# A change to a kernel

A Trainium2 kernel in Tile for eight cores. Each change is traced through the code before it is run; then its result is given, and at the end why.

## The inputs

From the reference program:

~~~python
D_MODEL = 1024
BATCH = 1
SEQ = 512
DEPTH = 2
N_MIXERS = 2
N_SSM_LAYERS = (DEPTH + 1) // 2
N_ATTN_LAYERS = DEPTH // 2
N_SUB = 3
D_FF = 2816
SSM_EXPAND = 2
D_INNER = SSM_EXPAND * D_MODEL
SSM_HEADDIM = 64
SSM_HEADS = D_INNER // SSM_HEADDIM
SSM_GROUPS = 4
SSM_STATE = 128
CONV_WIDTH = 3
CHUNK = 128
CONV_CH = D_INNER + 2 * SSM_GROUPS * SSM_STATE
SSM_IN = D_INNER + CONV_CH + 2 * SSM_HEADS
DA_HEADS = 8
DA_HEAD_DIM = 64
DA_V_DIM = 2 * DA_HEAD_DIM
DA_QK = DA_HEADS * 2 * DA_HEAD_DIM
DA_QKV = 2 * DA_QK + DA_HEADS * DA_V_DIM
Q_BLOCK = 128
ALPHA = (2 * DEPTH) ** 0.25
BETA = (8 * DEPTH) ** -0.25
LN_EPS = 1e-5
kernel_name = "hybrid_ssd_diffattn_macaron_deepnorm_adaln"
_drawn_inputs = setup_float32
def setup_float32(seed: int = 0) -> dict:
    key = jax.random.key(0)
    ks = jax.random.split(key, 24)
    f32 = jnp.float32
    nrm = lambda k, s, sc: jax.random.normal(k, s, f32) * sc
    NS, NA, H = N_SSM_LAYERS, N_ATTN_LAYERS, SSM_HEADS
    dt0 = jnp.exp(jax.random.uniform(ks[12], (NS, 2, H), f32) * (math.log(0.1) - math.log(0.001)) + math.log(0.001))
    return {
        "x": nrm(ks[0], (BATCH, SEQ, D_MODEL), 1.0),
        "c": nrm(ks[1], (BATCH, D_MODEL), 1.0),
        "ada_w": nrm(ks[2], (DEPTH, D_MODEL, N_SUB * 3 * D_MODEL), 0.1 * D_MODEL ** -0.5),
        "ada_b": nrm(ks[3], (DEPTH, N_SUB * 3 * D_MODEL), 0.01),
        "ln_g": 1.0 + nrm(ks[4], (DEPTH, N_SUB, D_MODEL), 0.01),
        "ln_b": nrm(ks[5], (DEPTH, N_SUB, D_MODEL), 0.01),
        "ffn_w_gate": nrm(ks[6], (DEPTH, 2, D_MODEL, D_FF), D_MODEL ** -0.5),
        "ffn_w_up": nrm(ks[7], (DEPTH, 2, D_MODEL, D_FF), D_MODEL ** -0.5),
        "ffn_w_down": nrm(ks[8], (DEPTH, 2, D_FF, D_MODEL), BETA * D_FF ** -0.5),
        "ssm_w_in": nrm(ks[9], (NS, D_MODEL, SSM_IN), D_MODEL ** -0.5),
        "ssm_conv_w": nrm(ks[10], (NS, CONV_WIDTH, CONV_CH), CONV_WIDTH ** -0.5),
        "ssm_conv_b": nrm(ks[11], (NS, CONV_CH), 0.01),
        "ssm_dt_bias": dt0 + jnp.log(-jnp.expm1(-dt0)),
        "ssm_a_log": jnp.log(jax.random.uniform(ks[13], (NS, 2, H), f32, 1.0, 16.0)),
        "ssm_d": 1.0 + nrm(ks[14], (NS, H), 0.01),
        "ssm_norm_g": 1.0 + nrm(ks[15], (NS, D_INNER), 0.01),
        "ssm_w_out": nrm(ks[16], (NS, D_INNER, D_MODEL), BETA * D_INNER ** -0.5),
        "attn_w_qkv": nrm(ks[17], (NA, D_MODEL, DA_QKV), D_MODEL ** -0.5),
        "attn_lambda": nrm(ks[18], (NA, 4, DA_HEAD_DIM), 0.1),
        "attn_subln_g": 1.0 + nrm(ks[19], (NA, DA_V_DIM), 0.01),
        "attn_w_out": nrm(ks[20], (NA, DA_HEADS * DA_V_DIM, D_MODEL), BETA * (DA_HEADS * DA_V_DIM) ** -0.5),
    }
def setup_float32(seed=0):
    import zlib
    import numpy as np
    out = dict(_drawn_inputs(seed))
    spreads = {}
    factors = {'ada_b': 4.031, 'ssm_conv_b': 8.0, 'ssm_d': 8.0, 'ssm_norm_g': 8.0, 'attn_subln_g': 8.0}
    for name, (base, spread) in spreads.items():
        noise = np.random.default_rng([zlib.crc32(name.encode()), seed]).standard_normal(out[name].shape)
        drawn = base * np.exp(spread * noise) if base else spread * noise
        out[name] = __import__('jax').numpy.asarray(drawn.astype(out[name].dtype))
    for name, factor in factors.items():
        out[name] = (out[name] * factor).astype(out[name].dtype)
    return out
def setup_inputs():
    return {k: jnp.asarray(v).astype(jnp.bfloat16) for k, v in setup_float32(0).items()}
~~~

## The kernel

This version passes the check below. Parts that the changes do not touch are left out, as marked.

~~~python
import math
import numpy as np
import ml_dtypes
from concourse import mybir
import concourse.bass as bass
BF = mybir.dt.bfloat16
F32 = mybir.dt.float32
ACT = mybir.ActivationFunctionType
ALU = mybir.AluOpType
AX = mybir.AxisListType
A8 = ("core_a", "core_b", "hbm")
GROUPS = [list(range(8))]
NSUB = 6
ALPHA = 4.0 ** 0.25
EPS = 1e-5
LAM_INIT = 0.8 - 0.6 * math.exp(-0.3)
def input_shard_spec():
    return {
        "c": (None, A8),
        "ada_w": (None, A8, None),
        "ffn_w_gate": (None, None, None, A8),
        "ffn_w_up": (None, None, None, A8),
# ... lines 23 to 30 left out
def kernel(tc, ins, outs):
    nc = tc.nc
    from contextlib import ExitStack
    with ExitStack() as es:
        ET = mybir.EngineType
        es.enter_context(tc.manual_schedule(engines={ET.PE, ET.Activation, ET.DVE, ET.Pool, ET.SP}))
        Kernel(tc, nc, ins, outs, es).build()
def weave(order, **gens):
    for name in order:
        next(gens[name], None)
    for g in gens.values():
        for _ in g:
            pass
class Kernel:
    def __init__(self, tc, nc, ins, outs, es):
        self.tc, self.nc, self.ins, self.outs = tc, nc, ins, outs
        self.const = es.enter_context(tc.sbuf_pool(name="const", bufs=1))
        self.wp = es.enter_context(tc.sbuf_pool(name="wp", bufs=1))
        self.ex = es.enter_context(tc.sbuf_pool(name="ex", bufs=1))
        self.wk = es.enter_context(tc.sbuf_pool(name="wk", bufs=1))
        self.sm = es.enter_context(tc.sbuf_pool(name="sm", bufs=4))
        self.ps = es.enter_context(tc.psum_pool(name="ps", bufs=1))
    def psum(self, tag, shape, dt=F32):
        return self.ps.tile(shape, dt, name="ps_" + tag, tag=tag, bufs={"mm": 3, "y": 3}.get(tag, 1))
    def ld(self, out, in_):
        ins = self.nc.sync.dma_start(out=out, in_=in_)
        if self.gate_ins is not None:
            info = mybir.DependencyInfo(mybir.DependencyClass.Sync, mybir.DependencyReason.DATA)
            self.tc.add_manual_dep(ins.ins, self.gate_ins.ins.name, info, reason="paced load")
        return ins
    def mark(self, ins):
        self.gate_ins = ins
    def next_loads(self, n):
        for _ in range(min(n, len(self.pend))):
            self.pend.pop(0)()
    def loads_first(self):
# ... lines 67 to 69 left out
        self.cT = const.tile([128, 1], BF, name="cT")
        ld(self.cT[:], ins["c"][:, :].rearrange("a p -> p a"))
        nc.scalar.preload_act_table_set("silu_and_others")
        self.aw = [wp.tile([128, 9216], BF, name="aw%d" % l, tag="aw") for l in range(2)]
        ld(self.aw[0][:, 0:2048], ins["ada_w"][0, :, 0:2048])
        self.xin = self.early.tile([128, 4, 1024], BF, name="xin")
# ... lines 76 to 83 left out
        self.cst = const.tile([128, 384], BF, name="cst")
        nc.scalar.dma_start(out=self.cst[:], in_=ctab[:, :])
        self.rows = [const.tile([128, 128], BF, name="rows%d" % r) for r in range(3)]
# ... lines 87 to 89 left out
        for l in range(2):
            for f in range(2):
                self.W[l, f] = (
                    wp.tile([128, 8, 352], BF, name="wg%d%d" % (l, f), tag="wg%d" % f),
                    wp.tile([128, 8, 352], BF, name="wu%d%d" % (l, f), tag="wu%d" % f),
                    wp.tile([128, 3, 1024], BF, name="wd%d%d" % (l, f), tag="wd%d" % f),
                )
    def load_ffn(self, l, f, part, ks=slice(0, 8)):
        ins, ld = self.ins, self.ld
        wg, wu, wd = self.W[l, f]
        if part < 2:
            w, n = ((wg, "ffn_w_gate"), (wu, "ffn_w_up"))[part]
            ld(w[:, ks], ins[n][l, f].rearrange("(k p) f -> p k f", p=128)[:, ks])
        else:
            ld(wd[:, 0:2, :], ins["ffn_w_down"][l, f, 0:256, :].rearrange("(k p) f -> p k f", p=128))
            ld(wd[0:96, 2, :], ins["ffn_w_down"][l, f, 256:352, :])
    def load_early(self):
        self.load_ffn(0, 0, 0, slice(0, 4))
    def load_aw(self, l, c0, c1):
        self.ld(self.aw[l][:, c0:c1], self.ins["ada_w"][l, :, c0:c1])
    def load_small(self, part):
        nc, ins, const, ld, pid = self.nc, self.ins, self.const, self.ld, self.pid
        R = self.rows[2]
# ... lines 113 to 127 left out
        else:
            self.dtb = const.tile([128, 8], BF, name="dtb")
            ld(self.dtb[:], ins["ssm_dt_bias"][0].flatten().partition_broadcast(128))
            self.alog = const.tile([128, 8], BF, name="alog")
            ld(self.alog[:], ins["ssm_a_log"][0].flatten().partition_broadcast(128))
            self.dsk = const.tile([128, 4], BF, name="dsk")
            ld(self.dsk[:], ins["ssm_d"][0].partition_broadcast(128))
            ld(self.rows[1][0:72, :], ins["ada_b"][1].rearrange("(b p) -> b p", p=128))
    def load_attn_small(self):
        nc, ins, const, ld, pid = self.nc, self.ins, self.const, self.ld, self.pid
        stab = nc.inline_tensor(np.array([[-(2.0 ** -(h + 1)) * 8.0] for h in range(8)], np.float32), name="stab")
        self.lamt = const.tile([128, 4, 64], BF, name="lamt")
        ld(self.lamt[:], ins["attn_lambda"][0].flatten().partition_broadcast(128).rearrange("p (a d) -> p a d", a=4))
        self.slope = const.tile([128, 1], F32, name="slope")
        ld(self.slope[:], stab[bass.ds(pid, 1), 0].partition_broadcast(128))
    def load_ssm(self):
# ... lines 144 to 147 left out
        self.wx = wp.tile([128, 8, 256], BF, name="wx")
        self.wz = wp.tile([128, 8, 256], BF, name="wz")
        self.wB = wp.tile([128, 8, 128], BF, name="wB")
        self.wC = wp.tile([128, 8, 128], BF, name="wC")
        self.wdt = wp.tile([128, 8, 64], BF, name="wdt")
        self.wso = wp.tile([128, 2, 1024], BF, name="wso")
# ... lines 154 to 160 left out
    def load_wso(self):
        self.ld(self.wso[:], self.ins["ssm_w_out"][0].rearrange("(k p) f -> p k f", p=128))
    def load_attn(self, part):
        wq, pid = self.ins["attn_w_qkv"], self.pid
        if part == 0:
            self.wqkv = [self.wp.tile([128, 8, 128], BF, name="wqkv%d" % j) for j in range(3)]
        if part < 3:
            self.ld(self.wqkv[part][:], wq[0, :, bass.ds(pid * 128 + 1024 * part, 128)].rearrange("(k p) f -> p k f", p=128))
        else:
            self.wao = self.wp.tile([128, 1024], BF, name="wao")
            self.ld(self.wao[:], self.ins["attn_w_out"][0])
    def consts(self):
        nc, const = self.nc, self.const
        self.ident = self.cst[:, 0:128]
        self.triF = self.cst[:, 128:256]
        self.triB = self.cst[:, 256:384]
        self.ones = const.tile([128, 128], BF, name="ones")
        nc.vector.memset(self.ones[:], 1.0)
        self.keep = const.tile([128, 512], BF, name="keep")
        nc.vector.memset(self.keep[:], 1.0)
        self.avg = const.tile([128, 128], BF, name="avg")
        nc.vector.memset(self.avg[:], 1.0 / 1024)
        self.chl = const.tile([128, 2], BF, name="chl")
        cf = const.tile([128, 1], F32, name="cf")
# ... lines 185 to 188 left out
        self.mods = [const.tile([128, 72], F32, name="mods%d" % l) for l in range(2)]
    def warm(self, n, tag="t"):
        p = self.psum(tag, [128, 512])
        for _ in range(n):
            self.nc.tensor.matmul(p[:], self.ones[:], self.keep[:], start=True, stop=True)
    def row_vec(self, r):
        nc = self.nc
        n = (72, 72, 115)[r]
        p = self.psum("t", [128, 128], BF)
        nc.tensor.transpose(p[:, 0:n], self.rows[r][0:n, :], self.cst[0:n, 0:n])
        v = self.const.tile([128, n], F32, name="vec%d" % r)
        nc.vector.tensor_copy(v[:], p[:, 0:n])
        self.vec[r] = v
    def ada(self, l, b0, b1, step=100, tag="t"):
# ... lines 203 to 209 left out
        part = self.const.tile([128, n], F32, name="part%d_%d" % (l, b0))
        self.last_part = nc.vector.tensor_reduce(out=part[:], in_=p[:, 0:n, :], axis=AX.X, op=ALU.add)
        allp = self.const.tile([128, 8, n], F32, name="allp%d_%d" % (l, b0))
        self.allgather(allp, part, "M")
        yield
        red = self.const.tile([128, n], F32, name="red%d_%d" % (l, b0))
        nc.vector.tensor_reduce(out=red[:], in_=allp[:].rearrange("p r b -> p b r"), axis=AX.X, op=ALU.add)
        nc.vector.tensor_tensor(out=self.mods[l][:, b0:b1], in0=red[:], in1=self.vec[l][:, b0:b1], op=ALU.add)
    def modvec(self, j, i):
        l, s = divmod(j, 3)
        return self.mods[l][:, (s * 3 + i) * 8 : (s * 3 + i + 1) * 8]
    def gate_vec(self, j):
        g = self.const.tile([128, 8], F32, name="gate%d" % j)
        f = 1.0 if j % 3 == 1 else 0.5
        self.nc.vector.tensor_scalar(out=g[:], in0=self.modvec(j, 2), scalar1=1.0, scalar2=f, op0=ALU.add, op1=ALU.mult)
        return g
    def ln_vecs(self, j):
# ... lines 227 to 231 left out
        s = const.tile([128, 8], F32, name="s%d" % j)
        t = const.tile([128, 8], F32, name="t%d" % j)
        m1 = const.tile([128, 8], F32, name="m1%d" % j)
        gA = const.tile([128, 8], F32, name="gA%d" % j)
        bA = const.tile([128, 8], F32, name="bA%d" % j)
# ... lines 237 to 244 left out
    def allgather(self, dst, src, stream):
        tc = self.tc
        with tc.collective(replica_groups=GROUPS, shared_outs=[dst[:]], sems=1, stream=stream) as cc:
            inc = cc.remote_dma_broadcast_einops(dst[:], src[:], remote_sem=cc.sems[0], repeat="R p f -> S p R f")
            cc.wait_inc(cc.sems[0], inc, acquire=[dst[:]])
    def alltoall(self, dst, src, stream):
        tc = self.tc
        with tc.collective(replica_groups=GROUPS, shared_outs=[dst[:]], sems=1, stream=stream) as cc:
            inc = cc.remote_dma_broadcast_einops(dst[:], src[:], remote_sem=cc.sems[0], rearrange="R p S f -> S p R f")
            cc.wait_inc(cc.sems[0], inc, acquire=[dst[:]])
    def first_input(self):
# ... lines 256 to 265 left out
        xown = self.early.tile([64, 1024], BF, name="xown")
# ... lines 267 to 271 left out
        u0 = self.early.tile([128, 8, 512], BF, name="u0")
        def flip(h, tag):
            banks = []
            for q in range(2):
                p = self.psum(tag, [128, 4, 256], BF)
                for k in range(4):
                    for cc in range(2):
                        nc.tensor.transpose(p[:, k, cc * 128 : (cc + 1) * 128], self.xin[:, 2 * h + cc, (4 * q + k) * 128 : (4 * q + k + 1) * 128], self.ident)
                banks.append(p)
            return banks
        def modulated(h, banks):
            for k in range(4):
                for q in range(2):
                    kk = 4 * q + k
                    o, i = u0[:, kk, h * 256 : (h + 1) * 256], banks[q][:, k, :]
                    if q and k:
                        nc.scalar.activation(o, i, ACT.Identity, bias=self.modvec(0, 0)[:, kk : kk + 1], scale=s[:, kk : kk + 1])
                    else:
                        nc.vector.tensor_scalar(out=o, in0=i, scalar1=s[:, kk : kk + 1], scalar2=self.modvec(0, 0)[:, kk : kk + 1], op0=ALU.mult, op1=ALU.add)
# ... lines 291 to 295 left out
        s = self.const.tile([128, 8], F32, name="s_in")
        nc.vector.tensor_scalar(out=s[:], in0=self.modvec(0, 1), scalar1=1.0, scalar2=None, op0=ALU.add)
        modulated(0, banks)
        def rest():
            modulated(1, flip(1, "y"))
            yield
            p = self.psum("t", [128, 8, 64], BF)
            for k in range(8):
                nc.tensor.transpose(p[:, k, :], xown[:, k * 128 : (k + 1) * 128], self.cst[0:64, 0:64])
            for h in range(2):
                xa = self.wk.tile([128, 8, 32], F32, name="xa%d" % h)
                nc.vector.tensor_scalar(out=xa[:], in0=p[:, :, 32 * h : 32 * h + 32], scalar1=ALPHA, scalar2=None, op0=ALU.mult)
                self.res[h] = xa
            yield
        self.res = [None, None]
        return [lambda k, h=h: u0[:, k, h * 256 : (h + 1) * 256] for h in range(2)], rest()
    def rsqrt(self, v, n):
        nc = self.nc
        I32 = mybir.dt.int32
        y = self.sm.tile([128, n], F32, name="rs_y%d" % n)
        t = self.sm.tile([128, n], F32, name="rs_t%d" % n)
# ... lines 317 to 326 left out
    def all_of(self, root):
        for y in root:
            pass
        return y
    def send(self, h, src):
        rec = self.ex.tile([128, 8, 256], BF, name="rec%d" % h)
        self.alltoall(rec, src, "AB"[h])
        self.rec[h] = rec
    def norm_half(self, j, h, vecs, peer=None):
# ... lines 336 to 341 left out
        zf = self.wk.tile([128, 8, 32], F32, name="zf%d" % h)
        nc.vector.tensor_tensor(out=flat(zf), in0=z[:], in1=flat(self.res[h]), op=ALU.add)
        zz = self.wk.tile([128, 2, 256], BF, name="zz%d" % h)
# ... lines 345 to 354 left out
        mean = self.sm.tile([128, 32], F32, name="mean")
        nc.vector.tensor_scalar(out=mean[:], in0=st[:, 0, :], scalar1=0.375, scalar2=None, op0=ALU.mult)
        m2 = self.sm.tile([128, 32], F32, name="m2")
        nc.vector.scalar_tensor_tensor(out=m2[:], in0=mean[:], scalar=64.0 / 9, in1=mean[:], op0=ALU.mult, op1=ALU.mult)
        var = self.sm.tile([128, 32], F32, name="var")
# ... lines 360 to 362 left out
        xc = self.wk.tile([128, 8, 32], F32, name="xc%d" % h)
        nc.vector.scalar_tensor_tensor(out=xc[:], in0=zf[:], scalar=0.375, in1=bt(mean[:]), op0=ALU.mult, op1=ALU.subtract)
        next(root)
        um = self.wk.tile([128, 8, 32], F32, name="um%d" % h)
        nc.vector.tensor_tensor(out=um[:], in0=xc[:], in1=bf(gA if last else s[:]), op=ALU.mult)
        other = iter(())
# ... lines 369 to 384 left out
        if not last:
            u = self.ex.tile([128, 256], BF, name="u%d" % h)
            nc.vector.tensor_tensor(out=u[:].rearrange("p (a b) -> p a b", a=8), in0=um[:], in1=bf(t[:]), op=ALU.add)
            xa = self.wk.tile([128, 8, 32], F32, name="xa%d" % h)
            uT = self.ex.tile([128, 8, 256], BF, name="uT%d" % h)
# ... lines 390 to 399 left out
    def finish(self, h, um, y, bias):
        nc, tc = self.nc, self.tc
        xb = self.wk.tile([128, 8, 32], BF, name="xb%d" % h)
        xo = self.wk.tile([32, 1024], BF, name="xout%d" % h)
# ... lines 404 to 417 left out
        xg = self.wp.tile([32, 2, 8, 512], BF, name="xg%d" % h, tag="aw")
# ... lines 419 to 425 left out
    def project_out(self, h, mats, gate, dve=(1, 3), loads=0, send=True):
        nc = self.nc
        src = self.ex.tile([128, 8, 256], BF, name="src%d" % h)
        M = len(mats)
        tags = ["y", "y", "mm" if M == 2 else "y", "mm"]
        banks = [self.psum(tags[fp], [128, 2, 256]) for fp in range(4 if M == 3 else 2)]
        def mms(p, fp, ns):
            for e in range(2):
                for n in ns:
                    lt, r = mats[n]
                    nc.tensor.matmul(p[:, e, :], lt(fp * 2 + e), r, start=e == 0 and n == 0, stop=n == M - 1, skip_group_check=True)
        if M == 3:
            for fp in range(4):
                mms(banks[fp], fp, (0, 1))
        g = gate()
        for fp in range(4):
            if fp == len(banks):
                banks.append(self.psum(tags[fp], [128, 2, 256]))
            p = banks[fp]
            mms(p, fp, (2,) if M == 3 else range(M))
            if fp in dve:
                o = src[:, :, fp * 64 : fp * 64 + 64].rearrange("p s (e t) -> p e s t", e=2)
                i = nc.vector.tensor_tensor(out=o, in0=p[:].rearrange("p e (s t) -> p e s t", t=32),
                                            in1=g[:, 2 * fp : 2 * fp + 2].unsqueeze(2).unsqueeze(3).to_broadcast([128, 2, 8, 32]), op=ALU.mult)
                if fp == 3 and loads:
                    self.mark(i)
            else:
                for e in range(2):
                    fb = fp * 2 + e
                    nc.scalar.activation(src[:, :, fb * 32 : (fb + 1) * 32], p[:, e, :].rearrange("p (s t) -> p s t", t=32), ACT.Copy, scale=g[:, fb : fb + 1])
            if fp == 3:
                self.src = src
                if send:
                    self.send(h, src)
                self.next_loads(loads)
            yield
    def ffn_half(self, j, h, gate):
# ... lines 463 to 465 left out
        hT = self.wk.tile([128, 3, 256], BF, name="hT%d" % h)
        u = self.u[h]
        N = (128, 128, 96)
        p = {}
        def mms(hb, e, ks=range(8)):
            n = N[hb]
            if e == 0 and ks[0] == 0:
                p[hb] = self.psum("mm", [128, 2, 256])
            w = (wg, wu)[e]
            for k in ks:
                nc.tensor.matmul(p[hb][:n, e, :], w[:, k, hb * 128 : hb * 128 + n], u(k), start=k == 0, stop=k == 7)
        def act(hb):
            n = N[hb]
            sg = self.wk.tile([128, 256], F32, name="sg", bufs=3)
            nc.scalar.activation(sg[:n], p[hb][:n, 0, :], ACT.Silu)
            nc.vector.tensor_tensor(out=hT[:n, hb, :], in0=sg[:n], in1=p[hb][:n, 1, :], op=ALU.mult)
# ... lines 482 to 504 left out
        yield from self.project_out(h, mats, gate, loads={(0, 1): 2, (2, 0): 3, (2, 1): 2, (3, 0): 2}.get((j, h), 0))
    def ssm_setup(self, part):
        nc, const = self.nc, self.const
        V = self.vec[2]
        pl = nc.gpsimd
        if part == 0:
            self.cdiag = const.tile([128, 4, 3, 128], BF, name="cdiag")
# ... lines 512 to 515 left out
        if part == 0:
            self.nw = const.tile([128, 2], F32, name="nw")
            pl.tensor_scalar(out=self.nw[:], in0=V[:, 96:98], scalar1=0.375, scalar2=None, op0=ALU.mult)
            self.dcol = const.tile([128, 2], F32, name="dcol")
# ... lines 520 to 522 left out
            self.id8 = const.tile([8, 8], F32, name="id8")
            pl.tensor_copy(self.id8[:], self.cst[0:8, 0:8])
            self.dtbf = const.tile([128, 8], F32, name="dtbf")
            pl.tensor_copy(self.dtbf[:], self.dtb[:])
            self.wdo = const.tile([128, 8, 2, 4], BF, name="wdo")
            pl.tensor_copy(self.wdo[:], self.wdt[:].rearrange("p k (d h) -> p k d h", d=2)[:, :, :, bass.ds(self.pid * 4, 4)])
        else:
            self.ddiag = const.tile([128, 2, 128], BF, name="ddiag")
            for b in range(2):
                nc.scalar.activation(self.ddiag[:, b, :], self.ident, ACT.Copy, scale=self.dcol[:, b : b + 1])
    def ssm_alloc(self):
        nc, mx = self.nc, self.mx
        self.S = S = {}
        S["raw"] = mx.tile([128, 4, 514], BF, name="raw")
        S["zs"] = mx.tile([128, 2, 512], BF, name="zs")
        S["xc"] = mx.tile([128, 4, 512], BF, name="xc")
        S["yz"] = mx.tile([128, 2, 512], F32, name="yz")
        S["sq"] = mx.tile([128, 2, 512], BF, name="sq")
        S["yn"] = mx.tile([128, 2, 512], BF, name="yn")
        S["Bt"] = mx.tile([128, 4, 128], BF, name="Bt")
        for n in ("dt", "ncs", "wdec", "dtot"):
            S[n] = [mx.tile([128, 2, 8], F32, name="%s%d" % (n, h)) for h in range(2)]
        for n in ("ah", "al"):
            S[n] = [mx.tile([128, 2, 8], BF, name="%s%d" % (n, h)) for h in range(2)]
# ... lines 547 to 549 left out
        self.Aneg = self.const.tile([128, 8], F32, name="Aneg")
# ... lines 551 to 554 left out
    def ssm_proj(self, h, w, b, out):
        for k in range(8):
            self.nc.tensor.matmul(out, w[:, k, b * 128 : (b + 1) * 128], self.u[h](k), start=k == 0, stop=k == 7)
    def ssm_dt(self, h):
        nc = self.nc
        u = self.u[h]
        pd = self.psum("mm", [8, 256])
        for k in range(8):
            nc.tensor.matmul(pd[:], self.wdo[:, k, :, :].rearrange("p d h -> p (d h)"), u(k), start=k == 0, stop=k == 7)
        dsb = self.mwk.tile([8, 256], F32, name="dsb")
        self.S["dsb", h] = dsb
        return nc.vector.tensor_copy(dsb[:], pd[:])
    def ssm_softplus(self, h, between=lambda: None):
        nc, S = self.nc, self.S
        dsb = S["dsb", h]
        pt = self.psum("t", [128, 2, 8])
        for cc in range(2):
            nc.tensor.transpose(pt[:, cc, :], dsb[:, cc * 128 : (cc + 1) * 128], self.id8[:])
        f32t = lambda n: self.mwk.tile([128, 2, 8], F32, name=n)
        dtr, ab, a = f32t("dtr"), f32t("ab"), f32t("a")
        bc8 = lambda v: v.unsqueeze(1).to_broadcast([128, 2, 8])
        dt, ah, al = S["dt"][h], S["ah"][h], S["al"][h]
        nc.vector.tensor_tensor(out=dtr[:], in0=pt[:], in1=bc8(self.dtbf[:]), op=ALU.add)
        nc.vector.scalar_tensor_tensor(out=ab[:], in0=dtr[:], scalar=-1.0, in1=dtr[:], op0=ALU.mult, op1=ALU.max)
        nc.scalar.activation(ab[:], ab[:], ACT.Exp, scale=-1.0)
        nc.scalar.activation(ab[:], ab[:], ACT.Ln, bias=1.0)
        between()
        nc.vector.scalar_tensor_tensor(out=dt[:], in0=dtr[:], scalar=0.0, in1=ab[:], op0=ALU.max, op1=ALU.add)
        nc.vector.tensor_tensor(out=a[:], in0=dt[:], in1=bc8(self.Aneg[:]), op=ALU.mult)
        nc.vector.tensor_copy(ah[:], a[:])
        nc.vector.tensor_tensor(out=al[:], in0=a[:], in1=ah[:], op=ALU.subtract)
    def ssm_cumsum(self, h):
        nc, S = self.nc, self.S
# ... lines 588 to 590 left out
        for d in range(2):
            o = cs[:, 0, :, 4 * d : 4 * d + 4]
            nc.tensor.matmul(o, tri[d], ah[:, :, 4 * d : 4 * d + 4], start=True, stop=False)
            nc.tensor.matmul(o, tri[d], al[:, :, 4 * d : 4 * d + 4], start=False, stop=True)
        nc.tensor.matmul(cs[:, 1], self.ones[:], ah[:], start=True, stop=False)
        nc.tensor.matmul(cs[:, 1], self.ones[:], al[:], start=False, stop=True)
        ncs, wdec, dtot = S["ncs"][h], S["wdec"][h], S["dtot"][h]
        nc.vector.tensor_scalar(out=ncs[:], in0=cs[:, 0], scalar1=-1.0, scalar2=None, op0=ALU.mult)
        nc.vector.tensor_tensor(out=wdec[:], in0=cs[:, 1], in1=ncs[:], op=ALU.add)
        nc.scalar.activation(wdec[:], wdec[:], ACT.Exp)
        nc.scalar.activation(dtot[:], cs[:, 1], ACT.Exp)
# ... lines 602 to 604 left out
    def ssm_masks(self, h, c2s=(0, 1)):
        nc, S = self.nc, self.S
        tri = (self.triF, self.triB)
        for c2 in c2s:
            m = [self.mwk.tile([128, 4, 128], BF, name="M%d" % d) if d else self.mx.tile([128, 4, 128], BF, name="M%d_%d" % (h, c2)) for d in range(2)]
            for d in range(2):
                i = nc.gpsimd.tensor_tensor(out=m[d][:], in0=tri[d].unsqueeze(1).to_broadcast([128, 4, 128]),
                                        in1=S["dt"][h][:, c2, 4 * d : 4 * d + 4].unsqueeze(2).to_broadcast([128, 4, 128]), op=ALU.mult)
            nc.gpsimd.tensor_tensor(out=m[0][:], in0=m[0][:], in1=m[1][:], op=ALU.add)
            S["M"][2 * h + c2] = m[0]
            if (h, c2) == (0, 0):
                self.mark(i)
                self.next_loads(7)
    def ssm_xbc(self, h, i, p):
        self.nc.scalar.copy(self.S["raw"][:, i : i + 2, 1 + h * 256 : 257 + h * 256], p[:])
    def ssm_conv(self, h, blocks=(2, 3, 0, 1)):
        nc, S = self.nc, self.S
        V = self.vec[2]
        lo, hi = ((0, 255), (255, 512))[h]
        for i in blocks:
            p = self.psum("mm", [128, 257])
            for jj in range(3):
                nc.tensor.matmul(p[:, 0 : hi - lo], self.cdiag[:, i, jj, :], S["raw"][:, i, lo + jj : hi + jj], start=jj == 0, stop=jj == 2)
            nc.scalar.activation(S["xc"][:, i, lo:hi], p[:, 0 : hi - lo], ACT.Silu, bias=V[:, 110 + i : 111 + i])
    def ssm_z_mm(self, h):
        pz = self.psum("mm", [128, 2, 256])
        for b in range(2):
            self.ssm_proj(h, self.wz, b, pz[:, b, :])
        return pz
    def ssm_z_act(self, h, pz):
        self.nc.scalar.activation(self.S["zs"][:, :, h * 256 : (h + 1) * 256], pz[:], ACT.Silu)
    def ssm_z(self, h):
        self.ssm_z_act(h, self.ssm_z_mm(h))
    def ssm_decay(self, cc, tag="mm"):
        nc, S = self.nc, self.S
        h, c2 = divmod(cc, 2)
        tri = (self.triF, self.triB)
        bc = []
        for d in range(2):
            p = self.psum(tag, [128, 4, 128])
            for hh in range(4):
                for n, v in enumerate((S["ah"][h], S["al"][h])):
                    nc.tensor.matmul(p[:, hh, :], v[:, c2, 4 * d + hh : 4 * d + hh + 1].to_broadcast([128, 128]), tri[d], start=n == 0, stop=n == 1)
            bc.append(p)
        S["bc", cc] = bc
    def ssm_t0(self, cc):
        S = self.S
        h, c2 = divmod(cc, 2)
        S[cc, "t1"] = t1 = self.mwk.tile([128, 4, 128], F32, name="t1")
        for hh in range(4):
            self.nc.scalar.activation(t1[:, hh, :], S["bc", cc][0][:, hh, :], ACT.Identity, bias=S["ncs"][h][:, c2, hh : hh + 1])
    def ssm_t1(self, cc):
        nc, S = self.nc, self.S
        h, c2 = divmod(cc, 2)
        bc, ncs = S["bc", cc], S["ncs"][h]
        if (cc, "t1") not in S:
            self.ssm_t0(cc)
        t1 = S[cc, "t1"]
        for hh in range(4):
            nc.vector.scalar_tensor_tensor(out=t1[:, hh, :], in0=bc[1][:, hh, :], scalar=ncs[:, c2, 4 + hh : 5 + hh], in1=t1[:, hh, :], op0=ALU.add, op1=ALU.min)
        S["t1", cc] = t1
    def ssm_exp(self, cc, parts=("ec", "E"), ds=(0, 1)):
        nc, S = self.nc, self.S
        if "ec" in parts:
            for d in ds:
                if (d, cc) in ((0, 0), (1, 3)):
                    continue
                ec = self.mx.tile([128, 4, 128], BF, name="ec%d_%d" % (d, cc))
                nc.scalar.activation(ec[:], S["bc", cc][d][:], ACT.Exp)
                S["ec"][d, cc] = ec
        if "E" in parts:
            E = self.mx.tile([128, 4, 128], BF, name="E%d" % cc)
            nc.scalar.activation(E[:], S["t1", cc][:], ACT.Exp)
            S["E"][cc] = E
    def ssm_em(self, cc):
        self.S["W"][cc] = self.S["E"][cc]
        self.nc.vector.tensor_tensor(out=self.S["E"][cc][:], in0=self.S["E"][cc][:], in1=self.S["M"][cc][:], op=ALU.mult)
    def ssm_tokens(self, cc):
        nc, S = self.nc, self.S
        sl = slice(cc * 128, (cc + 1) * 128)
        p = self.psum("mm", [128, 384], BF)
        for i in (2, 0, 1):
            nc.tensor.transpose(p[:, i * 128 : (i + 1) * 128], S["xc"][:, i, sl], self.ident)
        S["xt"][cc] = xt = self.mx.tile([128, 3, 128], BF, name="xt%d" % cc)
        if cc == 2:
            nc.vector.tensor_copy(xt[:].rearrange("p a b -> p (a b)"), p[:])
        else:
            nc.scalar.copy(xt[:].rearrange("p a b -> p (a b)"), p[:])
    def ssm_wdecs(self):
        nc, S = self.nc, self.S
        f = lambda t, cc: S[t][cc // 2][:, cc % 2, 0:4]
        b = lambda t, cc: S[t][cc // 2][:, cc % 2, 4:8]
        wv = S["wv"]
        wv.update({(0, 1, 2): f("wdec", 1), (0, 2, 3): f("wdec", 2),
                        (1, 3, 2): b("wdec", 3), (1, 2, 1): b("wdec", 2), (1, 1, 0): b("wdec", 1)})
        for d, cc, to in ((1, 3, 1), (1, 2, 0), (1, 3, 0), (0, 0, 2), (0, 1, 3), (0, 0, 3)):
            v = self.mx.tile([128, 4], F32, name="wv%d%d%d" % (d, cc, to))
            step = 1 if d == 0 else -1
            nc.gpsimd.tensor_tensor(out=v[:], in0=wv[d, cc, to - step], in1=(f if d == 0 else b)("dtot", to - step), op=ALU.mult)
            wv[d, cc, to] = v[:]
    def ssm_xw(self, d, cc, to, eng):
        S = self.S
        S["xw"][d, cc, to] = xw = self.mwk.tile([128, 4, 64], BF, name="xw%d%d%d" % (d, cc, to), bufs=1)
        eng.tensor_tensor(out=xw[:], in0=S["xt"][cc][:, 0:2, :].rearrange("p a (e d) -> p (a e) d", e=2),
                          in1=S["wv"][d, cc, to].unsqueeze(2).to_broadcast([128, 4, 64]), op=ALU.mult)
    def ssm_states(self, *targets):
        nc, S = self.nc, self.S
        n = len(targets)
        p = self.psum("z", [128, n, 256])
        for i, (d, to) in enumerate(targets):
            ccs = range(to) if d == 0 else range(3, to, -1)
            for cc in ccs:
                nc.tensor.matmul(p[:, i, :], S["xt"][cc][:, 2, :], S["xw"][d, cc, to][:].rearrange("p h d -> p (h d)"), start=cc == ccs[0], stop=cc == ccs[-1])
        hb = self.mx.tile([128, n, 256], BF, name="Hb%d%d" % targets[0])
        nc.scalar.copy(hb[:], p[:])
        for i, t in enumerate(targets):
            S["H"][t] = hb[:, i]
    def ssm_cb(self, cc):
        nc, S = self.nc, self.S
        sl = slice(cc * 128, (cc + 1) * 128)
        pcb = self.psum("t", [128, 128])
        nc.tensor.matmul(pcb[:], S["xc"][:, 2, sl], S["xc"][:, 3, sl], start=True, stop=True)
        S["cb", cc] = cb = self.mwk.tile([128, 128], BF, name="cb")
        nc.scalar.copy(cb[:], pcb[:])
    def ssm_mcb(self, cc):
        S = self.S
        self.nc.gpsimd.tensor_tensor(out=S["M"][cc][:], in0=S["M"][cc][:], in1=S["cb", cc][:].unsqueeze(1).to_broadcast([128, 4, 128]), op=ALU.mult)
    def ssm_w(self, cc):
        S = self.S
        S["W"][cc] = S["E"][cc]
        self.nc.vector.tensor_tensor(out=S["W"][cc][:], in0=S["E"][cc][:], in1=S["cb", cc][:].unsqueeze(1).to_broadcast([128, 4, 128]), op=ALU.mult)
    def ssm_ec(self, d, cc, eng):
        S = self.S
        ec = S["ec"][d, cc]
        eng.tensor_tensor(out=ec[:], in0=ec[:], in1=S["xc"][:, 3, cc * 128 : (cc + 1) * 128].unsqueeze(1).to_broadcast([128, 4, 128]), op=ALU.mult)
    def ssm_y(self, cc):
        nc, S = self.nc, self.S
        sl = slice(cc * 128, (cc + 1) * 128)
        y = self.psum("y", [128, 2, 128])
        for b in range(2):
            nc.tensor.matmul(y[:, b, :], self.ddiag[:, b, :], S["xc"][:, b, sl], start=b == 0, stop=False, skip_group_check=True)
        xt = S["xt"][cc][:, 0:2, :].rearrange("p a (e d) -> p (a e) d", e=2)
        for hh in range(4):
            o = y[64 * (hh % 2) : 64 * (hh % 2) + 64, hh // 2, :]
            ops = [(xt[:, hh, :], S["W"][cc][:, hh, :])]
            ops += [(S["H"][d, cc][:, 64 * hh : 64 * hh + 64], S["ec"][d, cc][:, hh, :]) for d in range(2) if (d, cc) in S["H"]]
            for n, (lt, r) in enumerate(ops):
                nc.tensor.matmul(o, lt, r, start=False, stop=n == len(ops) - 1, skip_group_check=True)
        nc.vector.tensor_tensor(out=S["yz"][:, :, sl], in0=y[:], in1=S["zs"][:, :, sl], op=ALU.mult)
        nc.scalar.activation(S["sq"][:, :, sl], S["yz"][:, :, sl], ACT.Square)
    def ssm_ssq(self, h):
        nc, S = self.nc, self.S
        pq = self.psum("mm", [128, 2])
        for c2 in range(2):
            cc = 2 * h + c2
            for b in range(2):
                nc.tensor.matmul(pq[:, c2 : c2 + 1], S["sq"][:, b, cc * 128 : (cc + 1) * 128], self.ones[:, 0:1], start=b == 0, stop=b == 1)
        ssq = self.mx.tile([128, 2], F32, name="ssq%d" % h)
        self.last = nc.vector.tensor_copy(ssq[:], pq[:])
        allq = self.mx.tile([128, 8, 2], F32, name="allq%d" % h)
        self.allgather(allq, ssq, "M")
        S["allq", h] = allq
    def ssm_rms_start(self, h):
        nc, S = self.nc, self.S
        allq = S["allq", h]
        q = self.mx.tile([128, 2], F32, name="q%d" % h)
        g0 = (self.pid // 2) * 2
        nc.vector.tensor_reduce(out=q[:], in_=allq[:, bass.ds(g0, 2), :].rearrange("p r c -> p c r"), axis=AX.X, op=ALU.add)
        nc.vector.tensor_scalar(out=q[:], in0=q[:], scalar1=1.0 / 512, scalar2=EPS, op0=ALU.mult, op1=ALU.add)
        return q
    def ssm_rms_rows(self, h, rq):
        nc, S = self.nc, self.S
        rh = self.mx.tile([128, 2], BF, name="rh%d" % h)
        rl = self.mx.tile([128, 2], BF, name="rl%d" % h)
        nc.vector.tensor_copy(rh[:], rq[:])
        nc.vector.tensor_tensor(out=rl[:], in0=rq[:], in1=rh[:], op=ALU.subtract)
        S["rb", h] = rb = self.psum("mm", [128, 2, 128])
        for c2 in range(2):
            for n, v in enumerate((rh, rl)):
                nc.tensor.matmul(rb[:, c2, :], v[:, c2 : c2 + 1].to_broadcast([128, 128]), self.ident, start=n == 0, stop=n == 1)
    def ssm_yn(self, h):
        nc, S = self.nc, self.S
        V = self.vec[2]
        hs = slice(h * 256, (h + 1) * 256)
        for b in range(2):
            nc.vector.scalar_tensor_tensor(out=S["yn"][:, b, hs], in0=S["yz"][:, b, hs], scalar=self.nw[:, b : b + 1],
                                           in1=S["rb", h][:].rearrange("p a b -> p (a b)"), op0=ALU.mult, op1=ALU.mult)
    def ssm_out(self, h, gate, dve):
        hs = slice(h * 256, (h + 1) * 256)
        mats = [(lambda fb, b=b: self.wso[:, b, fb * 128 : (fb + 1) * 128], self.S["yn"][:, b, hs]) for b in range(2)]
        return self.project_out(h, mats, gate, dve)
    def ssm(self):
        nc, S = self.nc, self.S
        V, G = nc.vector, nc.gpsimd
        EXP, SILU = "natural_log_exp_and_others", "silu_and_others"
        self.ssm_dt(0)
        yield
        p = self.psum("mm", [128, 2, 256])
        self.ssm_proj(0, self.wB, 0, p[:, 0, :])
        self.ssm_softplus(0)
# ... lines 805 to 807 left out
        yield
        p = self.psum("mm", [128, 2, 256])
        self.ssm_proj(0, self.wx, 0, p[:, 0, :])
        self.ssm_cumsum(0)
# ... lines 812 to 835 left out
        self.ssm_softplus(1, lambda: self.ssm_t1(1))
        p = self.psum("mm", [128, 2, 256])
        self.ssm_proj(1, self.wB, 0, p[:, 0, :])
        self.ssm_proj(1, self.wC, 0, p[:, 1, :])
# ... lines 840 to 842 left out
        self.ssm_xbc(1, 2, p)
        p = self.psum("mm", [128, 2, 256])
        self.ssm_proj(1, self.wx, 0, p[:, 0, :])
        self.ssm_proj(1, self.wx, 1, p[:, 1, :])
# ... lines 847 to 878 left out
        for d, cc, to in ((1, 3, 2), (0, 0, 2), (0, 1, 3), (0, 2, 3)):
# ... lines 880 to 917 left out
    def attn_setup(self):
        nc, const, wk = self.nc, self.const, self.wk
        lp = const.tile([128, 2, 64], F32, name="lp")
        lv = self.lamt[:].rearrange("p (a b) d -> p a b d", b=2)
        nc.vector.tensor_tensor(out=lp[:], in0=lv[:, :, 0, :], in1=lv[:, :, 1, :], op=ALU.mult)
        ls = const.tile([128, 2], F32, name="ls")
        nc.vector.tensor_reduce(out=ls[:], in_=lp[:], axis=AX.X, op=ALU.add)
        nc.scalar.activation(ls[:], ls[:], ACT.Exp)
        yield
        self.nlam = const.tile([128, 1], F32, name="nlam")
        nc.vector.tensor_scalar(out=self.nlam[:], in0=ls[:, 0:1], scalar1=LAM_INIT, scalar2=-1.0, op0=ALU.add, op1=ALU.mult)
        nc.vector.tensor_tensor(out=self.nlam[:], in0=self.nlam[:], in1=ls[:, 1:2], op=ALU.add)
        self.dist = const.tile([128, 896], F32, name="dist")
        nc.gpsimd.iota(self.dist[:], pattern=[[-1, 896]], base=384, channel_multiplier=1, allow_small_or_imprecise_dtypes=True)
        nc.scalar.activation(self.dist[:], self.dist[:], ACT.Abs)
        nc.scalar.activation(self.dist[:], self.dist[:], ACT.Copy, scale=self.slope[:, 0:1])
        self.subg = const.tile([128, 1], F32, name="subg")
        nc.vector.tensor_scalar(out=self.subg[:], in0=self.vec[2][:, 114:115], scalar1=1.0 - LAM_INIT, scalar2=None, op0=ALU.mult)
    def attn_proj(self, h):
        nc, S = self.nc, self.S
        u = self.u[h]
        hs = slice(h * 256, (h + 1) * 256)
        p = self.psum("mm", [128, 2, 256])
        for e in range(2):
            for k in range(8):
                nc.tensor.matmul(p[:, e, :], self.wqkv[e][:, k, :], u(k), start=k == 0, stop=k == 7)
            if e:
                nc.scalar.copy(S["qk"][:, :, hs], p[:])
            yield
        pv = self.psum("mm", [128, 256])
        for k in range(8):
            nc.tensor.matmul(pv[:], self.wqkv[2][:, k, :], u(k), start=k == 0, stop=k == 7)
        vs = self.mwk.tile([128, 256], BF, name="vs")
        nc.scalar.copy(vs[:], pv[:])
        yield
        p = self.psum("t", [128, 2, 128], BF)
        for cc in range(2):
            nc.tensor.transpose(p[:, cc, :], vs[:, cc * 128 : (cc + 1) * 128], self.ident)
        if h:
            nc.scalar.copy(S["vt"][:, 2 * h : 2 * h + 2, :], p[:])
        else:
            nc.vector.tensor_copy(S["vt"][:, 2 * h : 2 * h + 2, :], p[:])
        yield
    def attn_mm(self, i, m):
        qk = self.S["qk"]
        self.S["sc", i, m] = sc = self.psum("mm", [128, 512])
        self.nc.tensor.matmul(sc[:], qk[64 * m : 64 * m + 64, 0, i * 128 : (i + 1) * 128], qk[64 * m : 64 * m + 64, 1, :], start=True, stop=True)
    def attn_soft(self, i, m):
        nc, S, wk = self.nc, self.S, self.mwk
        if m == 0:
            S["sums", i] = self.sm.tile([128, 2], F32, name="sums")
            if i % 2 == 0:
                S["rs", i // 2] = self.mx.tile([128, 2, 2], F32, name="rs%d" % (i // 2))
        s = wk.tile([128, 512], F32, name="s%d" % m)
        mx = self.sm.tile([128, 1], F32, name="mx%d" % m)
        ins = nc.vector.tensor_tensor_reduce(out=s[:], in0=S["sc", i, m][:], in1=self.dist[:, 384 - 128 * i : 896 - 128 * i], scale=-0.125, scalar=3.0e38,
                                       op0=ALU.add, op1=ALU.min, accum_out=mx[:])
        if (i, m) == (0, 0):
            self.mark(ins)
            self.next_loads(3)
        S["pm", i, m] = pm = wk.tile([128, 512], BF, name="pm%d" % m)
        nc.scalar.activation(pm[:], s[:], ACT.Exp, bias=mx[:], scale=-1.0, accum_out=S["sums", i][:, m : m + 1])
    def attn_w(self, i):
        nc, S, wk = self.nc, self.S, self.mwk
        h, c2 = divmod(i, 2)
        rs = S["rs", h][:, c2, :]
        nc.vector.reciprocal(rs, S["sums", i][:])
        c = self.sm.tile([128, 1], F32, name="c")
        nc.vector.scalar_tensor_tensor(out=c[:], in0=rs[:, 1:2], scalar=self.nlam[:, 0:1], in1=S["sums", i][:, 0:1], op0=ALU.mult, op1=ALU.mult)
        yield
        S["w", i] = w = wk.tile([128, 512], BF, name="aw_")
        nc.vector.scalar_tensor_tensor(out=w[:], in0=S["pm", i, 1][:], scalar=c[:, 0:1], in1=S["pm", i, 0][:], op0=ALU.mult, op1=ALU.add)
        yield
    def attn_T(self, i):
        nc, S, wk = self.nc, self.S, self.mwk
        w = S["w", i]
        pt = self.psum("t", [128, 4, 128], BF)
        for jj in range(4):
            nc.tensor.transpose(pt[:, jj, :], w[:, jj * 128 : (jj + 1) * 128], self.ident)
        S["wT", i] = wT = wk.tile([128, 4, 128], BF, name="wT")
        nc.scalar.copy(wT[:], pt[:])
    def attn_o(self, i):
        nc, S = self.nc, self.S
        h, c2 = divmod(i, 2)
        if c2 == 0:
            S["o", h] = self.psum("y" if h else "z", [128, 2, 128])
            S["q", h] = self.mx.tile([128, 2], F32, name="q%d" % h)
        o = S["o", h]
        for jj in range(4):
            nc.tensor.matmul(o[:, c2, :], S["wT", i][:, jj, :], S["vt"][:, jj, :], start=jj == 0, stop=jj == 3)
        ob = self.mwk.tile([128, 128], F32, name="ob")
        nc.scalar.activation(ob[:], o[:, c2, :], ACT.Square, scale=S["rs", h][:, c2, 0:1], accum_out=S["q", h][:, c2 : c2 + 1])
    def attn_norm(self, h):
        nc, S = self.nc, self.S
        q, o = S["q", h], S["o", h]
        nc.vector.tensor_scalar(out=q[:], in0=q[:], scalar1=1.0 / 128, scalar2=EPS, op0=ALU.mult, op1=ALU.add)
        yield
        for r in self.rsqrt(q[:], 2):
            yield
        nc.vector.scalar_tensor_tensor(out=r[:], in0=r[:], scalar=0.375, in1=S["rs", h][:, :, 0], op0=ALU.mult, op1=ALU.mult)
        yield
        on = self.mwk.tile([128, 2, 128], BF, name="on")
        nc.vector.tensor_tensor(out=on[:], in0=o[:], in1=r[:].unsqueeze(2).to_broadcast([128, 2, 128]), op=ALU.mult)
        yield
        po = self.psum("zt"[h], [128, 2, 128], BF)
        for c2 in range(2):
            nc.tensor.transpose(po[:, c2, :], on[:, c2, :], self.ident)
        nc.scalar.activation(S["oT"][:, h * 256 : (h + 1) * 256], po[:].rearrange("p a b -> p (a b)"), ACT.Copy, scale=self.subg[:, 0:1])
        yield
    def attn_out(self, h, gate):
        S = self.S
        for _ in self.project_out(h, [(lambda fb: self.wao[:, fb * 128 : (fb + 1) * 128], S["oT"][:, h * 256 : (h + 1) * 256])], gate, () if h else (1, 3), send=h == 0):
            pass
    def attn_rest(self, gate, proj, nA):
        order = """p p p m00 m01 p s00 s01 m10 m11 s10 s11 m20 m21 w0 w0 m30 t0 k w1 w1 o0 t1 k o1 s20 m31 s21 s30 n0 n0 s31 n0 n0 n0 n0 w2 n0
                   n0 n0 w2 w3 w3 u0 j t2 j o2 j t3 j o3 j n1 n1 n1 n1 n1 n1 n1 n1 A n1 A u1 K A A S A"""
        step = {}
        for op in order.split():
            a = [int(c) for c in op[1:]]
            if op[0] == "m":
                self.attn_mm(*a)
            elif op[0] == "s":
                self.attn_soft(*a)
            elif op[0] == "t":
                self.attn_T(*a)
            elif op[0] == "o":
                self.attn_o(*a)
            elif op[0] == "k":
                self.warm(1, "y")
            elif op[0] == "p":
                next(proj)
            elif op[0] == "j":
                self.warm(1, "mm")
            elif op[0] == "K":
                self.warm(6, "mm")
            elif op[0] == "S":
                self.send(1, self.src)
            elif op[0] in "wn":
                if op not in step:
                    step[op] = (self.attn_w if op[0] == "w" else self.attn_norm)(*a)
                next(step[op])
            elif op[0] == "u":
                self.attn_out(a[0], gate)
                if a[0]:
                    self.nc.scalar.preload_act_table_set("silu_and_others")
            else:
                next(nA, None)
    def build(self):
# ... lines 1066 to 1073 left out
        V = {}
        gates = {}
        def gate(j):
            def get():
                if j not in gates:
                    gates[j] = self.gate_vec(j)
                return gates[j]
            return get
        def vecs(j):
            def get():
                if j not in V:
                    V[j] = self.ln_vecs(j)
                return V[j]
            return get
        P = self.pend
# ... lines 1089 to 1094 left out
        def ada_mid():
            ada = self.ada(0, 16, 24)
            next(ada)
            self.mark(self.last_part)
            self.load_aw(0, 3072, 6144)
            self.load_small(2)
            self.load_ssm()
            self.load_attn_small()
            yield
            yield from ada
            yield
        def ada_ssm():
            self.row_vec(2)
            ada = self.ada(0, 24, 48)
            next(ada)
            self.mark(self.last_part)
            self.next_loads(4)
            yield
            self.ssm_setup(0)
            yield
            next(ada, None)
            self.ssm_setup(1)
            yield
# ... lines 1118 to 1163 left out
        with tc.sbuf_pool(name="mx4", bufs=1) as self.mx, tc.sbuf_pool(name="mwk4", bufs=2) as self.mwk:
            self.S = {"qk": self.mx.tile([128, 2, 512], BF, name="qk"), "vt": self.mx.tile([128, 4, 128], BF, name="vt"), "oT": self.mx.tile([128, 512], BF, name="oT")}
# ... lines 1166 to 1174 left out
        last = self.norm_half(5, 1, vecs(5))
        self.warm(10, "mm")
        next(last)
        self.warm(3, "mm")
        next(last)
        self.warm(10, "mm")
        for _ in last:
            pass
    def after_mixer(self, j, vecs):
        for h in range(2):
            yield from self.norm_half(j, h, vecs(j))
    def ffn_a(self, i, j, gate, vecs):
        weave("fffnffnffnn", f=self.ffn_half(j, 0, gate(j)), n=self.norm_half(i, 1, vecs(i)))
    def ffn_b(self, j, gate, vecs):
        weave("fffnffnffnn", f=self.ffn_half(j, 1, gate(j)), n=self.norm_half(j, 0, vecs(j)))
~~~

## The check

Each version is built for the chip and then run in the instruction-level simulator with its race detector on. The run must end, and the outputs must be finite and agree with the reference within bounds. A version can fail by a data race, a semaphore race, a deadlock, NaN or inf, wrong values, a read of memory that it has not written, or a refusal by the build. The simulator fills memory that was never written with NaN and refuses most reads of bytes that still belong to an earlier tile. Tile gives a tile its slot at its first write; tiles of one tag take their slots in the order in which the code first writes them, while other ready work may be reordered; a deadlock over slots is found when the kernel is built. The race detector takes semaphore waits and drains, with what follows from them, as order. Queue order serves between TensorE's matmuls and transposes, except in the row-tile case below; on another engine it does not order a compute instruction's write after an earlier compute instruction's read, whatever the distance. It also counts as data races, when nothing orders them, two engines on one PSUM bank and 32-partition quadrant, reads included; two matmuls from different row tiles of one tiling mode into one bank and quadrant; and two Pool instructions in which different Q7 cores both read or both write the same 16 partitions, the cores being counted from each operand's start partition. A wait on an engine's compute instruction covers its earlier compute instructions. Most reads of SBUF or PSUM bytes last written under another tensor's name are refused, padding included.

## Change 1, to the kernel above

~~~diff
--- before.py
+++ after.py
@@ -937,16 +937,22 @@
         nc, S = self.nc, self.S
         u = self.u[h]
         hs = slice(h * 256, (h + 1) * 256)
-        p = self.psum("mm", [128, 2, 256])
-        for e in range(2):
+        tag = "y" if h else "mm"
+        for e in (1, 0):
+            p = self.psum(tag, [128, 256])
             for k in range(8):
-                nc.tensor.matmul(p[:, e, :], self.wqkv[e][:, k, :], u(k), start=k == 0, stop=k == 7)
-            if e:
-                nc.scalar.copy(S["qk"][:, :, hs], p[:])
+                nc.tensor.matmul(p[:], self.wqkv[e][:, k, :], u(k), start=k == 0, stop=k == 7)
+                if h and e == 0 and k == 3:
+                    yield
+            if h and e == 0:
+                yield
+            nc.scalar.copy(S["qk"][:, e, hs], p[:])
             yield
-        pv = self.psum("mm", [128, 256])
+        pv = self.psum(tag, [128, 256])
         for k in range(8):
             nc.tensor.matmul(pv[:], self.wqkv[2][:, k, :], u(k), start=k == 0, stop=k == 7)
+            if h and k == 3:
+                yield
         vs = self.mwk.tile([128, 256], BF, name="vs")
         nc.scalar.copy(vs[:], pv[:])
         yield
@@ -984,16 +990,14 @@
         nc.vector.reciprocal(rs, S["sums", i][:])
         c = self.sm.tile([128, 1], F32, name="c")
         nc.vector.scalar_tensor_tensor(out=c[:], in0=rs[:, 1:2], scalar=self.nlam[:, 0:1], in1=S["sums", i][:, 0:1], op0=ALU.mult, op1=ALU.mult)
-        yield
-        S["w", i] = w = wk.tile([128, 512], BF, name="aw_")
-        nc.vector.scalar_tensor_tensor(out=w[:], in0=S["pm", i, 1][:], scalar=c[:, 0:1], in1=S["pm", i, 0][:], op0=ALU.mult, op1=ALU.add)
-        yield
+        S["dc", i] = dc = wk.tile([128, 128], BF, name="dc")
+        nc.vector.tensor_scalar(out=dc[:], in0=self.ident, scalar1=c[:, 0:1], scalar2=None, op0=ALU.mult)
     def attn_T(self, i):
         nc, S, wk = self.nc, self.S, self.mwk
-        w = S["w", i]
-        pt = self.psum("t", [128, 4, 128], BF)
-        for jj in range(4):
-            nc.tensor.transpose(pt[:, jj, :], w[:, jj * 128 : (jj + 1) * 128], self.ident)
+        pt = self.psum("t", [128, 4, 128])
+        for m, r in enumerate((self.ident, S["dc", i][:])):
+            for jj in range(4):
+                nc.tensor.matmul(pt[:, jj, :], S["pm", i, m][:, jj * 128 : (jj + 1) * 128], r, start=m == 0 and jj == 0, stop=m == 1, skip_group_check=True)
         S["wT", i] = wT = wk.tile([128, 4, 128], BF, name="wT")
         nc.scalar.copy(wT[:], pt[:])
     def attn_o(self, i):
@@ -1029,8 +1033,8 @@
         for _ in self.project_out(h, [(lambda fb: self.wao[:, fb * 128 : (fb + 1) * 128], S["oT"][:, h * 256 : (h + 1) * 256])], gate, () if h else (1, 3), send=h == 0):
             pass
     def attn_rest(self, gate, proj, nA):
-        order = """p p p m00 m01 p s00 s01 m10 m11 s10 s11 m20 m21 w0 w0 m30 t0 k w1 w1 o0 t1 k o1 s20 m31 s21 s30 n0 n0 s31 n0 n0 n0 n0 w2 n0
-                   n0 n0 w2 w3 w3 u0 j t2 j o2 j t3 j o3 j n1 n1 n1 n1 n1 n1 n1 n1 A n1 A u1 K A A S A"""
+        order = """p p m00 m01 m10 s00 p s01 p s10 m11 p s11 p w0 m20 s20 m21 t0 s21 m30 w1 m31 s30 t1 o0 s31 k o1
+                   n0 w2 n0 n0 n0 n0 t2 n0 w3 n0 n0 n0 t3 u0 j o2 j o3 j n1 n1 n1 n1 n1 n1 n1 n1 A n1 A u1 K A A S A"""
         step = {}
         for op in order.split():
             a = [int(c) for c in op[1:]]
@@ -1052,9 +1056,11 @@
                 self.warm(6, "mm")
             elif op[0] == "S":
                 self.send(1, self.src)
-            elif op[0] in "wn":
+            elif op[0] == "w":
+                self.attn_w(*a)
+            elif op[0] == "n":
                 if op not in step:
-                    step[op] = (self.attn_w if op[0] == "w" else self.attn_norm)(*a)
+                    step[op] = self.attn_norm(*a)
                 next(step[op])
             elif op[0] == "u":
                 self.attn_out(a[0], gate)
~~~

### Trace

**Step 1, the hunks.**
- `attn_proj`: one `[128, 2, 256]` tile becomes two `[128, 256]` tiles, K (e=1) first. The tag is "mm" for h=0 and "y" for h=1. Half 1 gets extra yields.
- `attn_w`: no longer a generator. It drops `aw_` and writes `dc` = ident × c, bf16 `[128,128]`, 2 slots.
- `attn_T`: `pt` becomes F32 `[128,4,128]`, filled by 8 matmuls reading `pm` and `dc`.
- `order`: new string.
- Dispatcher: `w` is a plain call; `n` keeps its generator.

**Step 2, yield counts.** For h=0 the yields are: after K, after Q, after `vs`, after `vt`. That is 4, as before. For h=1: K copy (1), Q at k=3 (2), Q complete (3), Q copy (4), V at k=3 (5), `vs` copy (6), `vt` copy (7). The new order has p twice, then four single p's, so 6. Does the `vt` step run? The old order had 3 p's against 4 yields, and `vt` of half 1 had to be written, so one `next` must come from the left-out caller. A second would have raised StopIteration in the unguarded `next(proj)`. One plus 6 is 7, so the last p emits the `vt` copy.

The `n0` tokens number 9 before (2+4+1+2) and 9 now (1+4+1+3). The `n1` tokens are 8+1 in both. Each `w` appears once, and nothing else asks for its generator.

**Step 3, reads of qk and vt.** With the caller's step, K of half 1 is copied before the order begins. The two leading p's only issue Q matmuls. m00, m01 and m10 read query columns 0..255, written by half 0, and all 512 key columns, now present. The Q copy is the third p (after s00). m20 is the first reader of columns 256..383 and comes after it. The Q copy writes `[:, 0, 256:512]`, disjoint from what m00..m11 read. The first reader of `vt` is o0, after the last p. No read precedes its writer.

**Step 4, PSUM slots.** With h=1 in "y", K, Q and V take up to 3 "y" slots, each read by one ACT copy. The "mm" sequence inside the order begins with m00, m01, m10, m11, m20, m21, m30, m31. m11 takes the slot freed by s00, m20 by s01, m21 by s10, m30 by s11, m31 by s20. Each of those DVE reads stands earlier in the string. Q's accumulation stays open in its own "y" bank across a yield; the interleaved score matmuls are in "mm" banks, so no `start` clears it. Score matmuls alternate between row tiles at partitions 0 and 64, each in its own bank; a reused bank is first released by a DVE read, which orders them.

**Step 5, pm lifetime.** `pm0` and `pm1` have 2 slots each (`mwk4`, bufs=2), and the last reader of a `pm` is now PE in `attn_T`. s20 precedes t0: its Exp writes the third `pm0`, which needs the slot of (0,0). Does that close a cycle? ACT waits at s20's Exp for t0's matmuls. t0 on PE stands behind m20 and m21, whose slots need s01 and s10 on DVE, both earlier. t0 needs `dc0` (w0, ahead of s20 on DVE), `pm(0,1)` (earlier on ACT) and the "t" bank, whose prior reader, the half-1 `vt` copy, is earlier on ACT. Nothing t0 needs lies behind s20's Exp; t0's own `wT` copy comes after it. PE proceeds and frees the slot.

**Step 6, the same at s30.** Its Exp needs `pm0` of i=1, released by t1. t1 needs `dc1` (w1, before s30 on DVE), the "t" bank released by t0's `wT` copy (before s21 on ACT), and m30 and m31 on PE. m31 needs only s20's DVE part, which does not wait for s20's Exp. DVE's `s0` tile for i=3 needs the Exp of s10, already past; the one for i=2 needs s00's. s21 and s31 follow t0 and t1. This closes too, given that each engine's stream advances on its own.

**Step 7, the matmul arithmetic.** The stationary operand is `pm[:, jj block]`, queries × keys; the moving operand is ident or diag(c). The product is `pm.T @ diag`, keys × queries, column q scaled by c[q]. That equals the transpose of `pm0 + c*pm1`. Both operands are bf16 and the output is fp32. c is rounded to bf16, a relative error of at most about 2^-8 on the second term, while the sum no longer rounds before the transpose. This is ordinary bf16 error.

**Step 8, flags in pt.** `[128,4,128]` F32 is 2048 bytes, exactly one bank. Only m=0, jj=0 has start. The Trainium skill's PSUM page says it clears the whole bank's bits over the written quadrants, so jj=1..3 with m=0 overwrite, and m=1 then adds in all four blocks. That one `start` is on the first of the eight matmuls, so it cannot erase a later partial sum. ACT reads only after all eight.

**Step 9, dc and wT.** `tensor_scalar` on DVE takes bf16 `ident` and an fp32 `[128,1]` scalar, all in SBUF at partition 0: legal. `dc2` reuses `dc0`'s slot after t0, which precedes w2; `dc3` after t1. `wT` has 2 slots: t2 needs o0 and t3 needs o1, both earlier. `S["rs",1]` is made in s20 before w2 uses it. SBUF shrinks: `aw_` took 2×1024 bytes, `dc` takes 2×256.

**Step 10, the tail.** t2 and t3 now precede u0. `n0`'s `po` is in "z", so it does not compete for "t"; `n1`'s `po` in "t" follows t3's copy. u0 takes three "y" banks and one "mm"; o2's "y" follows once its readers finish, and those do not wait on o2.

**Step 11, forecast.** No fault emerged. The riskiest access is s20's Exp into a `pm0` slot that a later-written t0 still reads; it is closed by what t0 depends on, w0, m21, s01, s10 and the `vt` copy among them, all earlier on their engines. The residue is the left-out caller and the coherent bf16 rounding of c. The version should pass.

Verdict before the run: it passes the check (chance of passing: 82 in 100).

### Result

The version read memory that it had not written, or went out of bounds.

~~~text
concourse.bass_interp.WorkerFailure: Worker process crashed during simulation: 1 (exit code 1), 2 (exit code 1), 3 (exit code 1), 4 (exit code 1), 5 (exit code 1), 6 (exit code 1), 7 (exit code 1), 8 (exit code 1)
Worker 1 raised RuntimeError: Attempt to read data for sbuf tensor vt_2336 (id: 325) accessed memory that's potentially conflicting with
- raw_685 (line 536, id: 97)
(The other workers' errors are in this exception's `raised`, and on stderr.)
~~~

## Trying a fix

The message: a read of vt_2336 met bytes that still belong to raw_685, an SSM tile, so part of vt was never written. Step 2 miscounted. The old order holds four "p" (p p p, then one after m01), matching the four yields of the old attn_proj, so the left-out caller takes no step of half 1. The changed half 1 has seven yields, but the new order holds six "p". The sixth stops after the vs copy; the copy into vt[:, 2:4] is never emitted, and attn_o(0) reads all four blocks. A repair must supply a seventh step before o0. It must also precede s20: the copy needs "t" ahead of t0, and s20's Exp on ACT waits for t0. Between m20 and s20 meets both and keeps every yield the change added.

~~~diff
--- before.py
+++ after.py
@@ -1034,5 +1034,5 @@
             pass
     def attn_rest(self, gate, proj, nA):
-        order = """p p m00 m01 m10 s00 p s01 p s10 m11 p s11 p w0 m20 s20 m21 t0 s21 m30 w1 m31 s30 t1 o0 s31 k o1
+        order = """p p m00 m01 m10 s00 p s01 p s10 m11 p s11 p w0 m20 p s20 m21 t0 s21 m30 w1 m31 s30 t1 o0 s31 k o1
                    n0 w2 n0 n0 n0 n0 t2 n0 w3 n0 n0 n0 t3 u0 j o2 j o3 j n1 n1 n1 n1 n1 n1 n1 n1 A n1 A u1 K A A S A"""
         step = {}
~~~

Seven steps now meet seven yields, so the second half of vt is written before o0 and next(proj) does not overrun. K of half 1 is copied by the first p and Q by the fourth, before m20. The vt copy precedes both s20's Exp and t0, so the pm0 and "t" waits close. No tile is added. The remaining risk is a fault in the later order that the refused read hid. Chance of passing: 88 in 100.

The patched version passed the check.

The pass confirms that half 1, with its seven yields, needs seven steps; the patched version was not run on a chip. The patch cures the fault and keeps all seven yields. Three statements need correction. "A repair must supply a seventh step" is too strict: with one of the added yields removed, six steps would reach the `vt` copy. "It must also precede s20" is too strict: a step directly after `t0`, or between `t1` and `o0`, would serve too, since `t0` would not then wait for it. A step between `s30` and `t1` would not serve: `t1` would wait for the `vt` copy, which stands on ACT behind s30's Exp, and that Exp waits for `t1`. "No tile is added" is false: the seventh step allocates `p` in "t".

## Why change 1 failed

The deciding rule is the check's: most reads of bytes last written under another tensor's name are refused, `attn_o`'s read of `vt` here among them. Before the change, four `p` tokens against four yields took half 1 through its `vt` copy before `o0`.

A chip would be harmed too (not run): the code gives those two value blocks no data, so the attention sums would take stale bytes as V.

The trace in hindsight. Step 2 went wrong where it says "The old order had 3 p's against 4 yields". From that miscount it inferred a caller's `next`, and "One plus 6 is 7" then hid the missing step. With four against four, a caller's step of half 1 would have made the fourth `next(proj)` raise StopIteration in the passing kernel, so the printed lines exclude it.

Step 3 inherits the error. The first `p` does K's matmuls and copy, the second only Q's k=0..3, and the Q copy is the fourth `p`, after `s01`, not the third. K and Q are still written before their readers. But "The first reader of `vt` is o0, after the last p" is no defence, since the last `p` never reaches the `vt` copy. Step 5 leans on "the half-1 `vt` copy" as an earlier event, and step 11 counts it among the things "all earlier on their engines"; it is not issued in the failing version. The patched version issues it between `m20` and `s20`, where that argument about the "t" bank holds.

To carry over. When a change alters the yields of a generator driven by tokens in a schedule string, count old yields against old tokens and new against new, one by one. Then find the token that runs each write that a later step reads, and check that it stands before that step.
